# A change to a kernel

A Trainium2 kernel in raw Bass. Each change is traced through the code before it is run; then its result is given, and at the end why.

## The inputs

From the reference program:

~~~python
D_MODEL = 1024
BATCH = 1
SEQ = 512
DEPTH = 2
GRID_W = 64
N_MEM = 256
HEAD_DIM = 64
N_BRANCH = 4
BRANCH_WIDTH = D_MODEL // N_BRANCH
IN_WIDTH = 9 * BRANCH_WIDTH
RET_HEADS = BRANCH_WIDTH // HEAD_DIM
RET_CHUNK = 128
ROPE_THETA = 10000.0
POOL_WINDOWS = (2, 4, 8, 16)
POOL_GROUPS = len(POOL_WINDOWS)
POOL_GROUP_DIM = BRANCH_WIDTH // POOL_GROUPS
NA_HEADS = BRANCH_WIDTH // HEAD_DIM
NA_WIN_ROWS = 8
NA_WIN_COLS = 16
NA_QBLOCK_COLS = 16
NA_KBLOCK_COLS = 2 * NA_QBLOCK_COLS
MEM_HEADS = BRANCH_WIDTH // HEAD_DIM
FF_HIDDEN = -(-8 * D_MODEL // (3 * 256)) * 256
NEG_INF = -1e30
EPS = 1e-6
MEM_LEN = 256
NORM_EPS = 1e-6
BLOCK = 128
SWA_HEADS = 8
SWA_KV_HEADS = 2
SWA_WINDOW = 128
MLA_HEADS = 8
MLA_Q_RANK = 384
MLA_KV_RANK = 256
MLA_NOPE_DIM = 64
MLA_ROPE_DIM = 32
MLA_V_DIM = 64
A_Q = SWA_HEADS * HEAD_DIM
A_KV = SWA_KV_HEADS * HEAD_DIM
EVEN_IN = A_Q + 2 * A_KV + MLA_Q_RANK + MLA_KV_RANK + MLA_ROPE_DIM
DIL_HEADS = D_MODEL // HEAD_DIM
X_HEADS = 4
def setup_inputs(seed=0):
    out = dict(first_inputs(seed))
    for name, value in second_inputs(seed + 1).items():
        if name != "x":
            out[name + "_2"] = value
    return out
def setup_inputs(seed=0):
    import zlib
    import numpy as np
    out = dict(_drawn_inputs(seed))
    spreads = {}
    factors = {'norm_mem_g': 8.0,
     'ret_norm_g': 6.57,
     'pool_scale': 4.115,
     'na_q_norm_g': 8.0,
     'na_k_norm_g': 8.0,
     'na_rpb': 8.0,
     'mem_q_norm_g': 8.0,
     'mem_k_norm_g': 8.0,
     'norm_ffn_g': 2.91,
     'l0_mix_norm_2': 8.0,
     'l0_sinks_2': 64.0,
     'l0_q_norm_2': 8.0,
     'l0_kv_norm_2': 8.0,
     'l0_x_norm_2': 8.0,
     'l0_mem_norm_2': 8.0,
     'l0_ffn_norm_2': 8.0,
     'l1_mix_norm_2': 8.0,
     'l1_x_norm_2': 8.0,
     'l1_mem_norm_2': 8.0,
     'l1_ffn_norm_2': 25.116,
     'final_norm_2': 7.848}
    for name, (base, spread) in spreads.items():
        noise = np.random.default_rng([zlib.crc32(name.encode()), seed]).standard_normal(out[name].shape)
        drawn = base * np.exp(spread * noise) if base else spread * noise
        out[name] = __import__('jax').numpy.asarray(drawn.astype(out[name].dtype))
    for name, factor in factors.items():
        out[name] = (out[name] * factor).astype(out[name].dtype)
    return out
~~~

## The kernel

This version passes the check below. Parts that the changes do not touch are left out, as marked.

~~~python
from contextlib import ExitStack, contextmanager
import numpy as np
import concourse.bass as bass
from concourse import mybir
F32 = mybir.dt.float32
F32R = mybir.dt.float32r
I32 = mybir.dt.int32
ACT = mybir.ActivationFunctionType
ALU = mybir.AluOpType
AX_X = mybir.AxisListType.X
P = 128
D = 1024
S = 512
MEM = 256
HD = 64
KT = D // P
ST = S // P
MT = MEM // P
# ... lines 19 to 29 left out
RW, RA, RD = 4, 4, 2
# ... lines 31 to 33 left out
    at = 0
# ... lines 35 to 47 left out
def chunk_counts():
    ffn = sum(2 * g + KT for g in GROUPS)
    block1 = 24 + 5 * KT + KT + ffn
    even = 20 + KT + 16 + ffn
# ... lines 52 to 64 stand in the diff
class Counts:
    def __init__(self):
        self.n = {}
# ... lines 68 to 70 left out
    def take(self, name):
        i = self.n.get(name, 0)
        self.n[name] = i + 1
        return i
    def at(self, name, i):
        return i + 1 + CREDIT.get(name, 0) + self.loop.get(SAME.get(name, name), 0)
    def last(self, name):
        return self.at(name, self.n.get(name, 0) - 1)
# ... lines 79 to 83 left out
    def repeat(self, eng, times, per):
        first = dict(self.n)
# ... lines 86 to 100 left out
class Signalled:
    def __init__(self, ins, order):
        self.ins, self.order = ins, order
    def then_inc(self, sem, by):
        self.ins.then_inc(sem, by)
        self.order.last, self.order.item = sem, None
        self.order.count(sem)
    def release(self, pa_done, i):
        self.ins.then_inc(pa_done[i % RA], 1)
        self.order.last, self.order.item = pa_done[i % RA], i
class InOrder:
    def __init__(self, eng, counts, nc):
        self.eng, self.counts, self.last, self.item = eng, counts, None, None
        self.vector, self.scalar = nc.vector, nc.scalar
    def count(self, sem):
        given = self.counts.given
        given[sem.name] = given.get(sem.name, 0) + 1
# ... lines 118 to 120 left out
    def wait(self):
        if self.last and self.item is not None:
            self.eng.wait_ge(self.last, self.counts.bank(self.item)[1])
        elif self.last:
            c, name = self.counts, self.last.name
            self.eng.wait_ge(self.last, c.given[name] + CREDIT.get(name, 0) + c.loop.get(SAME.get(name, name), 0))
# ... lines 127 to 153 left out
class Phase:
    def __init__(self, kind, pairs, out, params=None, layer=0):
        self.kind, self.pairs, self.out, self.params, self.layer = kind, pairs, out, params or {}, layer
# ... lines 157 to 177 left out
        return p if self.kind in ("mem", "cross") else p % 2
    def key_tiles(self, i):
        if self.kind in ("dil", "mla"):
# ... lines 181 to 184 left out
    def values(self, vbuf, p, j, kt):
# ... lines 186 to 197 left out
        return vbuf[:, a:a + HD]
    def prepare(self, p):
        return [(self, p, what) for what in self.pieces()]
    def pieces(self):
        return {"dil": ("Cq", "Rq", "Ck", "Rk", "Cv", "Tv"), "cross": ()}[self.kind]
# ... lines 203 to 218 stand in the diff
        [(na, 1, "Nk"), (RET, 0, "Cq")],
        [(RET, 0, "Rq"), (RET, 0, "Ck")],
        [(RET, 0, "Rk"), (RET, 0, "Cg"), (RET, 0, "X")],
        [(RET, 1, "D")],
        [(RET, 1, "X"), (RET, 1, "Cq")],
        [(RET, 1, "Rq"), (RET, 1, "Ck")],
        [(RET, 1, "Rk"), (na, 1, "Cv")],
# ... lines 226 to 234 left out
def second(swa, mla):
    beside = [
        [(LAT, 4, "L")],
        [(swa, 1, "Cq")],
        [(swa, 1, "Rq"), (LAT, 0, "L"), (LAT, 0, "Vs")],
        [(LAT, 0, "V"), (LAT, 1, "L")],
        [(LAT, 2, "L"), (LAT, 0, "NV")],
        [(swa, 2, "Cq"), (LAT, 0, "Qs")],
        [(swa, 2, "Rq"), (swa, 3, "Cq"), (LAT, 0, "Q")],
# ... lines 244 to 271 stand in the diff
    tiles = [(ph, p, a) for ph in phases for p in range(ph.pairs) for a in range(len(ph.tiles))]
    for s in range(0, len(tiles) + 4, 2):
        if s < len(tiles):
            for what in "SN":
                for one in (s, s + 1):
                    yield (what, *tiles[one])
        for one in beside[s // 2]:
            yield ("piece", *one)
        for what, behind in (("T", 2), ("O", 4)):
# ... lines 281 to 291 left out
def schedule(ph, after=()):
# ... lines 293 to 306 left out
        for what, behind in (("T", 2), ("O", 4)):
# ... lines 308 to 310 left out
def build(nc, dram):
    ctx = ExitStack()
    with ctx:
        def sb(name, shape, dt=F32):
            return ctx.enter_context(nc.sbuf_tensor(name, shape, dt))
        def sem(name):
            return ctx.enter_context(nc.semaphore(name))
# ... lines 318 to 323 left out
        w_hi, w_lo = sb("w_hi", [P, RW, 1024], F32R), sb("w_lo", [P, RW, 1024], F32R)
# ... lines 325 to 336 left out
        vbuf = sb("vbuf", [P, 2048])
        work = sb("work", [P, 8, S])
        sm, pr, pt, sg = work[:, 0:4], work[:, 0:5], work[:, 5:7], work[:, 4:8]
        tabs = sb("tabs", [P, S])
        rope = sb("rope", [P, 4, S])
        mats = sb("mats", [P, 5, P])
        ident, blockones, ones, swap64, swap96 = (mats[:, k] for k in range(5))
        par = sb("par", [P, NCOL])
# ... lines 345 to 350 stand in the diff
        acc = qs[:, 1]
        band, band_keys, band_values = mrg[:, 5, 0:2 * P], mrg[:, 6], mrg[:, 7]
        latent_root = (qbuf[:, 3], vbuf[:, S:2 * S])
        mem_sq = b_all[:, KT + 4:KT + 8].rearrange("p a n -> p (a n)").rearrange("p (k n) -> p k n", n=MEM)
        mem_temps = (kbuf[:, 3, 0:MEM], kbuf[:, 3, MEM:2 * MEM])
        mem2_raw = vbuf[:, :].rearrange("p (k n) -> p k n", n=MEM)
        mem2_hl = tuple(m_hi[:, 4 * k:4 * k + 4].rearrange("p a n -> p (a n)").rearrange("p (k n) -> p k n", n=MEM)
# ... lines 358 to 361 left out
        early_values = mrg[:, 2:4].rearrange("p a n -> p (a n)")
        mem2_flat = mrg[:, 4:8].rearrange("p a n -> p (a n)")
        rooted_turns = sq
        rm_early, early_temps = mrg[:, 5, MEM:2 * MEM], (mrg[:, 4, 0:MEM], mrg[:, 4, MEM:2 * MEM])
# ... lines 366 to 368 left out
        turned = work[:, 7]
# ... lines 370 to 380 left out
        pa = [ctx.enter_context(nc.psum_tensor(f"pa{i}", [P, S], F32)) for i in range(RA)]
# ... lines 382 to 385 left out
        turn = sem("pool_turn")
        wsplit = sem("wsplit")
        cdone = sem("cdone")
# ... lines 389 to 393 left out
        pa_full = sem("pa_full")
        pa_done = [sem(f"pa_done{b}") for b in range(RA)]
        pd_full, pd_done = sem("pd_full"), sem("pd_done")
        sq_full, sq_used = sem("sq_full"), sem("sq_used")
# ... lines 398 to 417 left out
        rm_full = sem("rm_full")
# ... lines 419 to 432 left out
        def wait_read(eng, n, i):
            b, count = n.bank(i)
            eng.wait_ge(pa_done[b], count)
# ... lines 436 to 438 left out
        def _(sp):
            sp.dma_start(par[:], dram["par"]).then_inc(const_in, 16)
            def load(at, row):
                if at >= RR:
                    sp.wait_ge(wsplit, at - RR + 1)
                sp.dma_start(raw[:, at % RR], dram["w"][row]).then_inc(loaded[at % RR], 16)
            def load_halves(at, row, half):
# ... lines 446 to 451 stand in the diff
                    first += 1
                if last % RR:
                    straight(first, last - 1, ahead)
                    return load(last - 1, last - 1 + ahead)
                with sp.Fori(first // RR, last // RR) as i:
                    for j in range(RR):
                        sp.wait_ge(wsplit, (i - 1) * RR + j + 1)
                        sp.dma_start(raw[:, j], dram["w"][bass.ds(i * RR + j + ahead, 1)].rearrange("a p n -> (a p) n"))\
                          .then_inc(loaded[j], 16)
            load(0, FRONT[0])
            for k in range(KT):
                if k == KT // 2:
                    load(1, FRONT[1])
                sp.dma_start(x[:, k], dram["x"][:, k]).then_inc(x_in[k], 16)
            sp.dma_start(mraw, dram["mem"]).then_inc(aux_in[6], 16)
            sp.dma_start(mats[:], dram["mats"]).then_inc(mats_in, 16)
            n_front = len(FRONT)
            missing = 24 + 5 * KT - n_front
            for l in range(2):
# ... lines 471 to 487 stand in the diff
                pool.wait_ge(loaded[j % RR], (i * (RW // RR) + j // RR + 1) * 16)
                if not first:
                    pool.wait_ge(cdone, (i - 1) * RW + j + 1)
                pool.sem_inc(turn, 1)
                for at in (0, 512):
                    half = slice(at, at + 512)
                    ins = nc.gpsimd.tensor_scalar(w_hi[:, j, half], raw[:, j % RR, half], 1.0, 1.0, ALU.mult, ALU.mult)
# ... lines 495 to 511 left out
        def _(pe):
            n = Counts()
            mm = nc.tensor.matmul
            def next_chunk():
                c = n.take("cdone")
                if c:
                    pe.wait_ge(wsplit, n.at("wsplit", c))
                return c % RW
# ... lines 520 to 522 left out
            def bank_a():
                i = n.take("pa_done")
                wait_read(pe, n, i - RA)
                return pa[i % RA]
# ... lines 527 to 530 left out
            def products(out, weights, acts, first=True, last=True, hold=None, waits=None):
                k_n = len(weights)
                for k in range(k_n):
                    if waits:
                        waits(k)
# ... lines 536 to 545 left out
            H = (h_hi, h_lo)
            B = (b_hi, b_lo)
            MN = (mn_hi, mn_lo)
            EARLY = (mne_hi, mne_lo)
            def act_tile(src, k, cols=slice(None)):
                return src[0][:, k, cols], src[1][:, k, cols]
            def linear(bank, src=H, k_n=KT, k_0=0, width=S, slot=None, w_0=0, hold=None, waits=None):
                s = next_chunk() if slot is None else slot
                split, n.late_split = n.late_split, None
                inside, n.inside = n.inside, []
# ... lines 556 to 562 stand in the diff
                    if starts:
                        wait_first_chunk(k)
                    if split:
                        pe.wait_ge(split_full, split - (k_n - 1 - k))
                    elif own:
                        own(k)
                ins = products(bank[:, 0:width], [w_tile(s, w_0 + k) for k in range(k_n)],
                               [act_tile(src, k_0 + k) for k in range(k_n)], hold=hold, waits=waits)
                assert not inside
                if split and not starts:
# ... lines 573 to 578 stand in the diff
                    i = n.take("sq_used")
                    pe.wait_ge(sq_full, n.at("sq_full", i))
                    mm(bank[:, 0:width], mat, sq[:, i % 2, 0:width], start=(k == 0), stop=(k == k_n - 1))\
# ... lines 582 to 587 left out
            def stream_norm(final=False):
# ... lines 589 to 593 left out
                def sum_up():
# ... lines 595 to 597 left out
                    mm(bank[:, :], ones, pair2[:, last % 2], start=False, stop=True).then_inc(acc_used, 1)
# ... lines 599 to 602 left out
            def rot(mat):
# ... lines 604 to 606 left out
                n.take("pd_full")
                mm(bank[:, :], mat, qs[:, i], start=True, stop=True).then_inc(pd_full, 1)
                return n.take("qk_full")
# ... lines 610 to 616 stand in the diff
                n.qs_item[n.qs_n % 2] = n.n["pa_done"] - 1
                n.qs_n += 1
            def piece(ph, p, what):
                if what in ("Cq", "Ck"):
                    linear(bank_a()).then_inc(cdone, 1)
                    if ph.kind == "cross":
# ... lines 623 to 642 stand in the diff
                    linear(bank_a()).then_inc(cdone, 1)
                elif what == "Cv":
                    linear(bank_a()).then_inc(cdone, 1)
# ... lines 646 to 665 stand in the diff
                elif what == "Rr":
                    n.inside.append(lambda: rot(swap96))
                elif what in ("Qs", "Vs"):
                    pass
                elif what in ("Q", "V"):
                    k_n = 3 if what == "Q" else 2
                    bank = bank_a()
# ... lines 673 to 676 left out
                    ins.then_inc(pa_full, 1)
# ... lines 678 to 684 left out
                elif what == "U":
# ... lines 686 to 690 left out
                    for i in (2 * p, 2 * p + 1):
# ... lines 692 to 697 left out
                        if i < ST - 1:
                            n.take("pa_full")
                            ins.then_inc(pa_full, 1)
# ... lines 701 to 722 left out
                elif what == "Tv":
                    wait_read(pe, n, n.vt_item)
                    for first, last in ((0, 4), (4, 7)) if ph.kind == "na" else ((0, 4),):
                        bank = bank_a()
                        wide = HD if ph.kind == "na" else P
# ... lines 728 to 731 left out
                        ins.then_inc(pa_full, 1)
                elif what in ("Cg", "L"):
                    linear(bank_a()).then_inc(cdone, 1)
                elif what == "Cm":
                    s = next_chunk()
                    if p == 0:
                        pe.wait_ge(split_full, n.latents["NQ"])
                    for j in range(2):
# ... lines 740 to 742 left out
                        ins.then_inc(pa_full, 1)
                    linear(bank_a(), B, 2, 6, slot=s, w_0=6).then_inc(cdone, 1)
# ... lines 745 to 752 left out
            def run(steps):
                base, two = {}, []
                for what, ph, p, a in steps:
# ... lines 756 to 760 left out
                    if what == "S":
                        if a == 0:
                            if (ph.kind, p) in n.ready:
                                pe.wait_ge(qk_full, n.at("qk_full", n.ready.pop((ph.kind, p))))
# ... lines 765 to 767 left out
                            if ph.kind == "cross" and p == 0:
                                for item in n.cross_items:
                                    wait_read(pe, n, item)
# ... lines 771 to 780 left out
                    elif what == "T":
# ... lines 782 to 788 left out
                        ins.then_inc(pa_full, 1)
                    elif what == "O":
# ... lines 791 to 794 left out
                        wait_read(pe, n, base[ph.kind, p, a])
# ... lines 796 to 813 left out
            def retention():
                item = {}
                for i in range(2 * ST + 1):
                    if i < 2 * ST:
                        p, kt = divmod(i, ST)
                        if kt == 0:
                            pe.wait_ge(qk_full, n.at("qk_full", n.ready.pop(("ret", p))))
# ... lines 821 to 829 left out
                    if i >= 1:
# ... lines 831 to 833 left out
                        pe.wait_ge(pd_done, n.at("pd_done", item[i - 1, 1]))
# ... lines 835 to 857 left out
            def residual(src, k_n=KT, prepare=False, each=False):
# ... lines 859 to 864 left out
                with n.repeat(pe, 2, per):
                    for m in range(4):
                        waits = (lambda k: pe.wait_ge(split_full, split - KT + 1 + k)) if each and m == 0 else None
                        linear(bank_d(), src, k_n, hold=lambda: pe.wait_ge(split_full, split), waits=waits)\
# ... lines 869 to 871 left out
            def ffn(last=False, memory2_next=False):
                stream_norm()
                for number, g in enumerate(GROUPS):
                    def up():
                        linear(bank_a()).then_inc(cdone, 1)
                        n.take("late")
                        linear(bank_d()).then_inc(cdone, 1)
# ... lines 879 to 889 left out
                    if ends and memory2_next:
# ... lines 891 to 893 left out
                        mm(bank[:, 0:MEM], ones, mem2_flat[:, 0:MEM], start=True, stop=True).then_inc(pa_full, 1)
# ... lines 895 to 920 left out
            def memory(ph):
                steps = memory_steps(ph.pairs) if ph.layer else early_memory_steps()
                if ph.layer:
# ... lines 924 to 930 stand in the diff
                        piece(ph, m, what)
                        continue
# ... lines 933 to 948 stand in the diff
            pe.wait_ge(set_up, 1)
            for _ in range(12):
                mm(pd[0][:, 0:P], par[:, 0:P], par[:, 0:P], start=True, stop=True)
            def first_memory_root():
                bank = bank_a()
                pe.wait_ge(mem_sq_full, KT)
                for k in range(KT):
                    ins = mm(bank[:, 0:MEM], ones, mem_sq[:, k], start=(k == 0), stop=(k == KT - 1))
                n.take("pa_full")
                ins.then_inc(pa_full, 1)
            for k in range(KT):
                prepared()
            for l in range(2):
                stream_norm()
# ... lines 963 to 969 stand in the diff
                    if l == 0 and k == 3:
                        first_memory_root()
                    piece(*one)
                assert n.n.get("pd_done", 0) % RD == 0
                run(front(mem, na))
# ... lines 975 to 979 left out
            linear(bank_a()).then_inc(cdone, 1)
            note_qs()
            swa, mla = Phase("swa", 4, 0), Phase("mla", 4, 4)
# ... lines 983 to 1017 left out
        def _(act):
# ... lines 1019 to 1024 left out
            def full_a(by_chunk, sums=False):
                i = n.take("pa_done")
                if by_chunk:
                    act.wait_ge(cdone, n.last("cdone"))
                elif sums:
                    for _ in range(sums):
                        k = n.take("summed")
                    act.wait_ge(sq_used, n.at("sq_used", k))
                else:
                    act.wait_ge(pa_full, n.at("pa_full", n.take("pa_full")))
                return i
            def take_a(out, fn=ACT.Copy, by_chunk=True, view=None, **kw):
                if by_chunk:
                    n.take("cdone")
                i = full_a(by_chunk)
                src = pa[i % RA][:, :] if view is None else view(pa[i % RA])
                f(out, src, fn, **kw).release(pa_done, i)
                return i
            def square(src, width=S):
                i = n.take("sq_used")
                act.wait_ge(sq_used, n.free("sq_used", i, 2))
                f(sq[:, i % 2, 0:width], src, ACT.Square).then_inc(sq_full, 1)
            def root(out, size, width=S, k_n=1):
# ... lines 1048 to 1051 left out
                f(out, out, ACT.Exp, scale=-0.5).then_inc(rs_full, 1)
            def hi(dst, src, scale=1.0):
                n.take("split_full")
                f(dst, src, ACT.Copy, scale=scale).then_inc(hi_full, 1)
# ... lines 1056 to 1059 left out
            def exact_root(out, i, width=S, kept=mean, size=D):
# ... lines 1061 to 1065 left out
                f(out, out, ACT.Exp, scale=-0.5).then_inc(rs_full, 1)
            def root_and_square(r, r2, mean_square, scale, **kw):
# ... lines 1068 to 1070 left out
                return f(r2, r, ACT.Square, scale=1.0 if not kw else (0.5 * scale) ** 0.5).then_inc(rs_full, 1)
# ... lines 1072 to 1099 left out
            def head_root(user, width=S):
# ... lines 1101 to 1103 left out
                g = n.take("root")
                i = full_a(False, 1)
                root_and_square(pair2[:, g % 2, 0:width], head_mean[g % 2][:, 0:width], pa[i % RA][:, 0:width], 1.0 / HD,
                                bias=epst[:, 0:1])
# ... lines 1108 to 1113 stand in the diff
                    if ph.kind == "cross":
                        not_here()
                    elif ph.kind in ("na", "mem"):
                        n.take("qk_full")
                        wait_read(act, n, not_here())
                        square(qbuf[:, ph.q_slot(p, 0)] if what == "Cq" else kbuf[:, ph.k_slot(p, 0)])
                    else:
                        to_qs(scale)
                elif what == "Km":
                    n.take("qk_full")
# ... lines 1124 to 1133 stand in the diff
                    act.wait_ge(root_kept, 16)
                    act.wait_ge(dt_part, n.at("dt_part", n.take("dt")))
                    chain(f(lg[:, 1, :], lg[:, 0, :], ACT.Exp, scale=-1.0))
# ... lines 1137 to 1141 left out
                elif what in ("Cv", "Cp"):
                    not_here()
                elif what == "Cg":
                    n.silu.append(not_here())
                elif what in ("Nq", "Nk"):
                    head_root(n.take("turned"), MEM if (ph.kind, what) == ("mem", "Nk") else S)
                elif what == "Md":
                    for k, h in enumerate((h_hi, h_lo)):
# ... lines 1150 to 1160 stand in the diff
                    take_a(vbuf[:, (p % 2) * 512:(p % 2) * 512 + 512], by_chunk=False)
                elif what == "Tv":
                    at = (p % 2) * 1024
                    take_a(vbuf[:, at:at + 512], by_chunk=False)
                    take_a(vbuf[:, at + 512:at + 896], by_chunk=False, view=lambda b: b[:, 0:384])
                elif what == "L":
                    n.latents[p] = not_here()
# ... lines 1168 to 1196 left out
                elif what == "Cm":
# ... lines 1198 to 1202 left out
                    f(kbuf[0:HD, ph.k_slot(p, 0)], bank[0:HD, :], ACT.Copy).then_inc(kcopy, 1)
# ... lines 1204 to 1213 left out
            def run(steps):
                banks = 0
                for what, ph, p, a in steps:
# ... lines 1217 to 1227 left out
                    if what == "S":
# ... lines 1229 to 1235 left out
                        ins = f(pr[:, g % 5, 0:kn * P], src, ACT.Exp, bias=nm[:, g % 4:g % 4 + 1],
                                scale=1.0 if bare else -1.0, accum_out=ls[:, g % 4:g % 4 + 1])
# ... lines 1238 to 1348 left out
                for k in tiles:
                    hi(mn_hi[:, k], mraw[:, k], col(name, k))
            def memory(ph, name):
# ... lines 1352 to 1364 stand in the diff
                act.dma_start(dst, src).then_inc(s, 16)
            def load_mem(name, to=mraw):
                n.take("mem_in")
                load(to, dram[name], aux_in[6])
# ... lines 1369 to 1379 left out
            for l in range(2):
# ... lines 1381 to 1383 left out
                    for k in range(KT):
                        f(mem_sq[:, k], mraw[:, k], ACT.Square).then_inc(mem_sq_full, 1)
                    act.wait_ge(mem_sq_full, KT)
# ... lines 1387 to 1393 stand in the diff
                if l == 0:
                    act.wait_ge(rm_full, 1)
                    load(kept_root, rm_a, root_kept)
                run(front(mem, na))
                load(count, dram["count"], aux_in[3])
                load(poolw, dram["poolw"][l], aux_in[1])
# ... lines 1400 to 1410 left out
                def sines(number):
# ... lines 1412 to 1415 left out
                    if number == 1:
                        act.wait_ge(aux_in[6], 16 * n.n["mem_in"])
                        for k in range(KT):
                            f(mem2_hl[0][:, k], mem2_raw[:, k], ACT.Copy, scale=col("b0_mem", k)).then_inc(mem2_hi, 1)
                        for at in (0, 1024):
                            f(mem2_flat[:, at:at + 1024], vbuf[:, at:at + 1024], ACT.Square).then_inc(mem2_sq, 1)
# ... lines 1422 to 1433 left out
            swa, mla = Phase("swa", 4, 0), Phase("mla", 4, 4)
# ... lines 1435 to 1446 left out
            def cross_and_ffn(l):
                cross = Phase("cross", 4, 4, layer=l)
# ... lines 1449 to 1465 left out
        def _(dve):
# ... lines 1467 to 1478 left out
            def to_t(make, width=S):
                g = n.take("t_full")
                make(t[:, g % 2, 0:width]).then_inc(t_full, 1)
# ... lines 1482 to 1510 left out
            def of_memory(dst, rm):
                n.take("cdone")
                dve.wait_ge(cdone, n.last("cdone"))
                i = n.take("pa_done")
                v.tensor_tensor(dst, pa[i % RA][:, 0:MEM], rm, ALU.mult).release(pa_done, i)
# ... lines 1516 to 1540 left out
            def late_a(dst):
# ... lines 1542 to 1544 left out
                v.tensor_tensor(dst, pa[i % RA][:, :], rx[:, :], ALU.mult).then_inc(late, 1)
            def rooted(dst, grouped=False, scale=None):
# ... lines 1547 to 1549 left out
                src, root = pa[i % RA][:, :], rx[:, :]
                if grouped:
                    src, root = by_column_group(src), by_column_group(root)
# ... lines 1553 to 1575 left out
            def note_a(k=1, is_qs=False):
                for _ in range(k):
                    n.take("pa_done")
                if is_qs:
                    n.qs_item[n.qs_n % 2] = n.n["pa_done"] - 1
                    n.qs_n += 1
            def head_normed(out, gain, width=S):
# ... lines 1583 to 1587 left out
                v.scalar_tensor_tensor(out, rope[:, 3, 0:width], 1.5, out, ALU.subtract, ALU.mult).then_inc(qk_full, 1)
# ... lines 1589 to 1591 left out
            def piece(ph, p, what):
                if what in ("Cq", "Ck"):
                    if ph.kind in ("na", "mem"):
                        rooted(qbuf[:, ph.q_slot(p, 0)] if what == "Cq" else kbuf[:, ph.k_slot(p, 0)],
                               ph.kind == "na")
                    elif ph.kind == "cross":
                        rooted(qbuf[:, p], scale=float(P) ** -0.5)
                    else:
                        n.take("cdone")
                        note_a(1, True)
                elif what == "Cv":
# ... lines 1603 to 1611 stand in the diff
                elif what == "G":
                    l = n.take("rates")
                    dec = par[:, COLS[f"a{l}_decf"]:COLS[f"a{l}_decf"] + 8]
# ... lines 1615 to 1629 left out
                elif what == "Rq":
                    if ph.kind == "mla":
                        roped(qbuf[0:96, ph.q_slot(p, 0)], slice(0, 96), 2, with_root=False).then_inc(qk_full, 1)
# ... lines 1633 to 1636 left out
                elif what == "Rq2":
                    roped(qbuf[0:96, ph.q_slot(p, 1)], slice(0, 96), 2, with_root=False).then_inc(qk_full, 1)
# ... lines 1639 to 1643 left out
                elif what == "Nk":
                    wide = MEM if ph.kind == "mem" else S
                    head_normed(kbuf[:, ph.k_slot(p, 0), 0:wide], ph.params["k"], wide)
                elif what in ("Md", "Rc"):
                    pass
                elif what == "Mk":
# ... lines 1650 to 1659 stand in the diff
                    n.take("cdone")
                    note_a(1, True)
                elif what == "Rr":
                    roped(kbuf[HD:96, 0], slice(HD, 96), 2).then_inc(qk_full, 1)
                elif what in ("Qs", "Vs"):
                    pass
                elif what in ("Q", "V"):
                    note_a()
                elif what in ("NQ", "NV"):
# ... lines 1669 to 1676 left out
                    for k in tiles:
                        gain = col("b0_qn", k) if k < 3 else col("b0_kvn", k - 3)
                        one = k + up, to_t(lambda o: scaled(o, crope[:, k], gain, r)), out
# ... lines 1680 to 1710 left out
            def run(steps):
                gs = {}
                for what, ph, p, a in steps:
# ... lines 1714 to 1740 left out
                    elif what == "N":
                        g = gs[ph.kind, p, a]
                        one = slice(g % 4, g % 4 + 1)
# ... lines 1744 to 1770 left out
            def retention(l):
                first = n.n["pv_done"]
                dve.wait_ge(pv_done, n.at("pv_done", first - 1))
                for i in range(2 * ST + 1):
                    if i < 2 * ST:
# ... lines 1776 to 1779 left out
                        if i >= 2:
                            dve.wait_ge(pv_done, n.at("pv_done", first + 2 * (i - 2) + 1))
# ... lines 1782 to 1815 left out
            def pool_steps(l):
# ... lines 1817 to 1822 left out
                for m in range(2):
# ... lines 1824 to 1826 left out
                    base = lambda rows, a, b: flat(m, a, b, rows)
# ... lines 1828 to 1878 left out
            def ffn(next_name, between=None, beside=None):
                stream_norm()
                for number, g in enumerate(GROUPS):
                    def up(j):
# ... lines 1883 to 1894 left out
                        else:
                            one = bass.ds(j, 1)
# ... lines 1897 to 1940 left out
            def memory(ph, name):
                if ph.layer:
                    memory_norm(name)
                stream_norm()
# ... lines 1945 to 1954 stand in the diff
            chain(v.memset(epst[:, 1:2], 1.0))
            dve.wait_ge(const_in, 16)
            for b in range(RA):
# ... lines 1958 to 2013 left out
            for l in range(2):
# ... lines 2015 to 2018 left out
                if l:
                    dve.wait_ge(root_back, 16)
# ... lines 2021 to 2027 stand in the diff
                    piece(*one)
                run(front(mem, na))
# ... lines 2030 to 2046 left out
            swa, mla = Phase("swa", 4, 0), Phase("mla", 4, 4)
# ... lines 2048 to 2050 left out
            roped(band_keys, slice(0, P), 0, with_root=False, turns=rooted_turns).then_inc(qk_full, 1)
# ... lines 2052 to 2064 left out
            def cross_and_ffn(l):
                cross = Phase("cross", 4, 4, layer=l)
# ... lines 2067 to 2091 left out
    out, at = [], 0
# ... lines 2093 to 2101 left out
def _stream(a):
# ... lines 2103 to 2118 left out
    def cross(l):
# ... lines 2120 to 2154 left out
def _params(a):
# ... lines 2156 to 2175 left out
    row = np.arange(P)
# ... lines 2177 to 2209 left out
def _na_bias(rpb):
# ... lines 2211 to 2214 left out
    for b in range(4):
# ... lines 2216 to 2219 left out
        row = kr[None] - qr[:, None] + 7
# ... lines 2221 to 2245 left out
~~~

## The check

Each version is built for the chip and then run in the instruction-level simulator with its race detector on. The run must end, and the outputs must be finite and agree with the reference within bounds. A version can fail by a data race, a semaphore race, a deadlock, NaN or inf, wrong values, a read of memory that it has not written, or a refusal by the build. The simulator fills memory that was never written with NaN and refuses most reads of bytes that still belong to an earlier tile.

## Change 1, to the kernel above

~~~diff
--- before.py
+++ after.py
@@ -52,13 +52,13 @@
     odd = 24 + KT + 16 + ffn
     return block1, even, odd
 NCHUNK = 2 * chunk_counts()[0] + chunk_counts()[1] + chunk_counts()[2]
-FRONT = [0, 1, 7, 4, 2, 3, 5, 8, 6, 9, 10, 12, 13, 15, 16, 17, 11, 19, 14, 18, 20, 21, 24, 25, 26, 27]
+FRONT = [0, 1, 7, 4, (2, 0), (2, 1), 5, 8, 6, 9, 10, 12, 13, 15, 16, 17, 11, 19, 14, 18, 20, 21, 24, 25, 26, 27]
 for _m in range(1, KT):
     FRONT += [24 + 5 * _m + b for b in range(4)] + [23 + 5 * _m]
 FRONT.append(23 + 5 * KT)
 LAYER = chunk_counts()[0]
-SECOND = [0, 2, 1, 9, 10, 3, 6, 7, 8, 4, 5, 11, 12, 36, 32, 13, 37, 33, 14, 34, (20, 0), 15, 35, (22, 0), 16, 38,
-          (24, 0), 39, (26, 0), (20, 1), (22, 1), (24, 1), (26, 1), 28, 29, 30, 31]
+SECOND = [0, 2, 1, 9, 10, 3, 6, 7, 8, 4, 5, 11, 12, 36, 37, 13, (32, 0), (32, 1), 38, 14, (34, 0), (34, 1),
+          (20, 0), 15, 39, (22, 0), 16, (24, 0), (26, 0), (20, 1), (22, 1), (24, 1), (26, 1), 28, 29, 30, 31]
 NLOADED = NCHUNK - 2 * (24 + 5 * KT - len(FRONT)) - 3
 CREDIT = {"pd_done": RD, "sq_used": 2, "acc_part": 2, "qk_full": 2, "e_full": 0, "pv_done": 2}
 SAME = {"wsplit": "cdone", "sx_full": "acc_part", "hi_full": "split_full", "sq_full": "sq_used", "mrg_full": "mrg"}
@@ -203,16 +203,17 @@
 RET, LAT = Phase("ret", 2, 0), Phase("latents", 1, 0)
 CROSS = Phase("cross", 4, 4)
 def memory_steps(tiles):
-    return [("Cq", 0), ("Cq", 1), ("Cq", 2), ("Cq", 3), ("V", 0), ("V", 1), ("VT", 0), ("V", 2), ("VT", 1), ("V", 3),
-            ("VT", 2), ("K", 0), ("VT", 3), ("K", 1), ("K", 2), ("K", 3)]
+    return [("Cq", 0), ("Cq", 1), ("Cq", 2), ("Cq", 3), ("V", 0), ("V", 1), ("V", 2), ("V", 3),
+            ("K", 0), ("K", 1), ("K", 2), ("K", 3)]
 def early_memory_steps():
     return [("Cq", m) for m in range(4)]
-def before_front(mem, na):
+def before_front(mem, na, l):
+    turn = [(mem, 0, "Tr")] if l == 0 else []
     return [(mem, 0, "Cq"), (mem, 1, "Cq"), (na, 0, "Cq"), (mem, 0, "Nq"), (mem, 1, "Nq"), (na, 0, "Nq"),
-            (mem, 0, "Km"), (mem, 0, "Vm"), (mem, 1, "Vm"), (mem, 0, "Tm"), (mem, 0, "Nk"), (mem, 1, "Km")]
+            (mem, 0, "Km"), (mem, 0, "Vm"), *turn, (mem, 1, "Vm"), (mem, 0, "Nk"), (mem, 1, "Km")]
 def front(mem, na):
     beside = [
-        [(mem, 0, "Dl"), (mem, 1, "Tm"), (na, 0, "Ck"), (mem, 1, "Nk")],
+        [(mem, 0, "Dl"), (na, 0, "Ck"), (mem, 1, "Nk")],
         [(na, 0, "Cv"), (na, 0, "Nk")],
         [(na, 1, "Cq"), (na, 0, "Tv"), (RET, 0, "G")],
         [(na, 1, "Nq"), (na, 1, "Ck"), (RET, 0, "D")],
@@ -244,28 +245,27 @@
         [(LAT, 0, "Kr")],
         [(swa, 3, "Rq"), (LAT, 0, "U"), (CROSS, 0, "Md"), (LAT, 0, "NQ")],
         [(LAT, 1, "U"), (LAT, 1, "NQ")],
-        [(CROSS, 0, "Kx"), (LAT, 2, "NQ")],
-        [(LAT, 0, "Rr"), (CROSS, 0, "Vx"), (LAT, 3, "NQ")],
+        [(CROSS, 0, "Kx"), (LAT, 2, "NQ"), (CROSS, 0, "Tr")],
+        [(LAT, 0, "Rr"), (CROSS, 1, "Kx"), (LAT, 3, "NQ")],
         [(mla, 0, "Cm")],
-        [(mla, 0, "Rq"), (mla, 0, "Rq2"), (CROSS, 1, "Kx"), (LAT, 0, "Rc")],
-        [(CROSS, 1, "Vx"), (CROSS, 0, "Tx")],
-        [(mla, 1, "Cm"), (CROSS, 1, "Tx")],
+        [(mla, 0, "Rq"), (mla, 0, "Rq2"), (CROSS, 0, "Vx"), (CROSS, 1, "Vx"), (LAT, 0, "Rc")],
+        [(CROSS, 2, "Kx")],
+        [(mla, 1, "Cm")],
         [],
-        [(mla, 1, "Rq"), (mla, 1, "Rq2"), (CROSS, 2, "Vx")],
-        [(LAT, 0, "A"), (CROSS, 2, "Tx")],
+        [(mla, 1, "Rq"), (mla, 1, "Rq2"), (CROSS, 2, "Vx"), (CROSS, 3, "Vx")],
+        [(LAT, 0, "A")],
         [(LAT, 1, "A")],
         [(mla, 2, "Cm")],
-        [(mla, 2, "Rq"), (mla, 2, "Rq2"), (CROSS, 3, "Vx")],
-        [(LAT, 2, "A"), (CROSS, 3, "Tx")],
+        [(mla, 2, "Rq"), (mla, 2, "Rq2"), (CROSS, 3, "Kx")],
+        [(LAT, 2, "A")],
         [(LAT, 3, "A")],
         [(mla, 3, "Cm")],
-        [(mla, 3, "Rq"), (mla, 3, "Rq2"), (CROSS, 2, "Kx")],
-        [(LAT, 4, "A")],
+        [(mla, 3, "Rq"), (mla, 3, "Rq2"), (LAT, 4, "A")],
         [(LAT, 5, "A")],
-        [(CROSS, 3, "Kx"), (CROSS, 0, "Mk")],
-        [(LAT, 6, "A")],
+        [],
+        [(LAT, 6, "A"), (CROSS, 0, "Mk")],
         [(LAT, 7, "A")],
-        [], [], [],
+        [], [], [], [],
     ]
     return one_run((swa, mla), beside)
 def one_run(phases, beside):
@@ -345,6 +345,7 @@
         epst = sb("epst", [P, 2])
         nm, ls, rl, es = (sb(n, [P, 4]) for n in ("nm", "ls", "rl", "es"))
         lg = sb("lg", [P, 5, 8])
+        rm_cols = sb("rm_cols", [P, 2, MT])
         sgain = sb("sgain", [P, 4])
         rm_a, rm_x = vbuf[:, 2048 - MEM:2048], rope[:, 2, 0:MEM]
         nsink = sb("nsink", [P, 8])
@@ -446,6 +447,11 @@
                 sp.wait_ge(wsplit, at - RR + 1)
                 part = dram["w"][row:row + 2, :, 512 * half:512 * half + 512].rearrange("a p n -> p a n")
                 sp.dma_start(raw[:, at % RR].rearrange("p (a n) -> p a n", a=2), part).then_inc(loaded[at % RR], 16)
+            def load_any(at, base, row):
+                if isinstance(row, int):
+                    load(at, base + row)
+                else:
+                    load_halves(at, base + row[0], row[1])
             def straight(first, last, ahead):
                 if first % RR:
                     load(first, first + ahead)
@@ -471,17 +477,19 @@
                 begin = l * (LAYER - missing)
                 for k, row in enumerate(FRONT):
                     if l or k >= RR:
-                        load(begin + k, l * LAYER + row)
+                        load_any(begin + k, l * LAYER, row)
                     if l == 0 and k == RR:
                         sp.dma_start(rope[:, 0:2], dram["rope1"]).then_inc(rope_in, 16)
                 straight(begin + n_front, (l + 1) * (LAYER - missing), (l + 1) * missing)
             begin = 2 * (LAYER - missing)
             for k, row in enumerate(SECOND):
-                if isinstance(row, int):
-                    load(begin + k, 2 * LAYER + row)
-                else:
-                    load_halves(begin + k, 2 * LAYER + row[0], row[1])
-            straight(begin + len(SECOND), NLOADED, 2 * missing + 3)
+                load_any(begin + k, 2 * LAYER, row)
+            ahead = 2 * missing + 3
+            values = NCHUNK - (chunk_counts()[2] - 24 - KT) + 4
+            straight(begin + len(SECOND), values - ahead, ahead)
+            for c in range(4):
+                load_halves(values - ahead + c, values + 2 * (c // 2), c % 2)
+            straight(values - ahead + 4, NLOADED, ahead)
         @block.gpsimd
         def _(pool):
             def split(i, j, first):
@@ -556,7 +564,7 @@
                 starts = n.n["cdone"] == 1
                 own = waits
                 def waits(k):
-                    if inside and k in (3, 5):
+                    if inside and k in ((3, 5) if k_n == KT else (1, 3)):
                         turn = inside.pop(0)
                         if turn:
                             turn()
@@ -573,6 +581,30 @@
                     n.sum_up()
                 return ins
             n.late_split, n.inside = None, []
+            def values_of_memory(c, memory, waits=None):
+                s = next_chunk()
+                if c % 2 == 0:
+                    n.value_bank = bank_a()
+                inside, n.inside = n.inside, []
+                for k in range(KT // 2):
+                    for i in range(MT):
+                        at = slice(P * i, P * i + P)
+                        mh, ml = (m[:, KT // 2 * (c % 2) + k, at] for m in memory)
+                        for e, (a, b) in enumerate(((mh, w_hi), (mh, w_lo), (ml, w_hi))):
+                            weights = b[:, s].rearrange("p (a k n) -> p k a n", a=2, n=P)[:, k]
+                            ins = mm(n.value_bank[:, 2 * P * i:2 * P * i + 2 * P], a, weights,
+                                     start=(c % 2 == 0 and k == 0 and i == 0 and e == 0),
+                                     stop=(c % 2 == 1 and k == KT // 2 - 1 and i == MT - 1 and e == 2))
+                    if inside and k in (1, 2):
+                        inside.pop(0)()
+                assert not inside
+                ins.then_inc(cdone, 1)
+            def turn_root(root):
+                bank = bank_a()
+                n.take("pa_full")
+                for i in range(MT):
+                    ins = nc.tensor.transpose(bank[:, P * i:P * i + P], root[:, P * i:P * i + P], ident)
+                ins.then_inc(pa_full, 1)
             def square_sum(k_n, mat, width=S, bank=None):
                 bank = bank or bank_a()
                 for k in range(k_n):
@@ -610,7 +642,6 @@
             n.qs_item = [0, 0]
             n.qs_n = 0
             n.ready = {}
-            n.vm_item = {}
             n.cross_items = []
             n.latents = {}
             def note_qs():
@@ -623,20 +654,17 @@
                         n.cross_items = n.cross_items[-7:] + [n.n["pa_done"] - 1]
                     elif ph.kind not in ("na", "mem"):
                         note_qs()
-                elif what in ("Km", "Vm"):
+                elif what == "Km":
                     bank = bank_a()
-                    if (what, p) == ("Km", 0):
+                    if p == 0:
                         pe.wait_ge(split_full, n.last("split_full"))
                     linear(bank, MN, width=MEM).then_inc(cdone, 1)
-                    n.vm_item[p] = n.n["pa_done"] - 1 if what == "Vm" else n.vm_item.get(p)
-                elif what == "Tm":
-                    bank = bank_a()
-                    n.take("pa_full")
-                    wait_read(pe, n, n.vm_item[p])
-                    for i in range(MT):
-                        ins = nc.tensor.transpose(bank[:, P * i:P * i + P],
-                                                  turned[:, MEM * p + P * i:MEM * p + P * i + P], ident)
-                    ins.then_inc(pa_full, 1)
+                elif what == "Vm":
+                    values_of_memory(p, MN)
+                elif what == "Tr":
+                    if ph.kind == "mem":
+                        pe.wait_ge(rm_full, 1)
+                    turn_root(rm_a if ph.kind == "mem" else rm_early)
                 elif what in ("D", "X", "Dl", "G"):
                     pass
                 elif what in ("Cp", "Z"):
@@ -646,20 +674,13 @@
                     n.vt_item = n.n["pa_done"] - 1
                 elif what in ("Md", "Mk", "Rc"):
                     pass
-                elif what in ("Kx", "Vx"):
+                elif what == "Kx":
                     bank = bank_a()
-                    if (what, p) == ("Kx", 0):
+                    if p == 0:
                         pe.wait_ge(mem2_back, 32)
                     linear(bank, EARLY, width=MEM).then_inc(cdone, 1)
-                    n.vm_item[p] = n.n["pa_done"] - 1 if what == "Vx" else n.vm_item.get(p)
-                elif what == "Tx":
-                    bank = bank_a()
-                    n.take("pa_full")
-                    wait_read(pe, n, n.vm_item[p])
-                    at = MEM * (p % 2)
-                    for i in range(MT):
-                        ins = nc.tensor.transpose(bank[:, P * i:P * i + P], turned[:, at + P * i:at + P * i + P], ident)
-                    ins.then_inc(pa_full, 1)
+                elif what == "Vx":
+                    values_of_memory(p, EARLY)
                 elif what == "Kr":
                     linear(bank_a()).then_inc(cdone, 1)
                     note_qs()
@@ -924,7 +945,6 @@
                     for m in range(KT):
                         n.take("split_full")
                 split = n.last("split_full")
-                item = {}
                 n.cross_items.clear()
                 for what, m in steps:
                     if what == "Cq":
@@ -933,16 +953,7 @@
                     if (what, m) == ("V", 0):
                         pe.wait_ge(split_full, split)
                     if what == "V":
-                        linear(bank_a(), MN, width=MEM).then_inc(cdone, 1)
-                        item[m] = n.n["pa_done"] - 1
-                    elif what == "VT":
-                        bank = bank_a()
-                        n.take("pa_full")
-                        wait_read(pe, n, item[m])
-                        for i in range(MT):
-                            ins = nc.tensor.transpose(bank[:, P * i:P * i + P], work[:, 4 + m % 2, P * i:P * i + P],
-                                                      ident)
-                        ins.then_inc(pa_full, 1)
+                        values_of_memory(m, MN)
                     else:
                         linear(bank_a(), MN, width=MEM).then_inc(cdone, 1)
                         n.cross_items = n.cross_items[-7:] + [n.n["pa_done"] - 1]
@@ -963,7 +974,7 @@
                 for m in range(KT):
                     n.take("split_full")
                 mem, na = Phase("mem", 2, 6), Phase("na", 2, 4)
-                for k, one in enumerate(before_front(mem, na)):
+                for k, one in enumerate(before_front(mem, na, l)):
                     if l == 0 and k == 2:
                         pe.wait_ge(mats_in, 16)
                         n.sum_up()
@@ -1108,6 +1119,16 @@
             def not_here():
                 n.take("cdone")
                 return n.take("pa_done")
+            def values_of_memory(c, out, wide, which, first=0):
+                n.take("cdone")
+                if c % 2 == 0:
+                    return
+                i = full_a(True)
+                for k in range(MT):
+                    at = first + wide * k + P * (c - 1)
+                    ins = f(out[:, at:at + 2 * P], pa[i % RA][:, 2 * P * k:2 * P * k + 2 * P], ACT.Copy,
+                            scale=rm_cols[:, which, k:k + 1])
+                ins.release(pa_done, i)
             def piece(ph, p, what):
                 if what in ("Cq", "Ck"):
                     scale = {"dil": 0.125, "swa": 0.125}.get(ph.kind, 1.0) if what == "Cq" else 1.0
@@ -1124,10 +1145,10 @@
                     wait_read(act, n, not_here())
                     square(kbuf[:, p, 0:MEM], MEM)
                 elif what == "Vm":
-                    not_here()
-                elif what == "Tm":
-                    take_a(vbuf[:, 1024:1024 + MT * 256].rearrange("p (i c) -> p i c", i=MT)[:, :, p * P:p * P + P],
-                           by_chunk=False, view=lambda b: b[:, 0:MT * P].rearrange("p (i c) -> p i c", i=MT))
+                    values_of_memory(p, vbuf, 2 * P, 0, first=1024)
+                elif what == "Tr":
+                    take_a(rm_cols[:, int(ph.kind == "cross")], by_chunk=False,
+                           view=lambda b: b[:, 0:MT * P].rearrange("p (i c) -> p c i", i=MT)[:, 0])
                 elif what == "Dl":
                     load(distance, dram["delta"], aux_in[2])
                 elif what == "G":
@@ -1150,11 +1171,10 @@
                         load(h[:, 0:4].bitcast(F32), kept_mem2[k], mem2_back)
                 elif what == "Mk":
                     pass
-                elif what in ("Kx", "Vx"):
+                elif what == "Kx":
                     not_here()
-                elif what == "Tx":
-                    take_a(early_values.rearrange("p (i c) -> p i c", i=MT)[:, :, p * P:p * P + P],
-                           by_chunk=False, view=lambda b: b[:, 0:MT * P].rearrange("p (i c) -> p i c", i=MT))
+                elif what == "Vx":
+                    values_of_memory(p, early_values, 4 * P, 1)
                 elif what == "Tv" and ph.kind == "swa":
                     take_a(band_values, by_chunk=False)
                 elif what == "Tv" and ph.kind != "na":
@@ -1352,13 +1372,11 @@
                 if ph.layer:
                     memory_norm(name)
                 stream_norm()
-                wide = ph.pairs * P
                 for what, m in memory_steps(ph.pairs) if ph.layer else early_memory_steps():
                     if what == "Cq":
                         piece(ph, m, what)
-                    elif what == "VT":
-                        take_a(vbuf[:, 0:MT * wide].rearrange("p (i c) -> p i c", i=MT)[:, :, m * P:m * P + P],
-                               by_chunk=False, view=lambda b: b[:, 0:MT * P].rearrange("p (i c) -> p i c", i=MT))
+                    elif what == "V":
+                        values_of_memory(m, vbuf, 4 * P, 1)
                     else:
                         not_here()
             def load(dst, src, s):
@@ -1387,7 +1405,7 @@
                 act.wait_ge(split_full, n.last("split_full"))
                 load(nabias[:], dram["nabias"][l], aux_in[0])
                 mem, na = Phase("mem", 2, 6), Phase("na", 2, 4)
-                for k, one in enumerate(before_front(mem, na)):
+                for k, one in enumerate(before_front(mem, na, l)):
                     if l == 0 and k == 3:
                         exact_root(rm_a, full_a(False), MEM, kept=mem_temps[0])
                     piece(*one)
@@ -1603,9 +1621,10 @@
                     rooted(turned, ph.kind == "na")
                 elif what == "Km":
                     of_memory(kbuf[:, p, 0:MEM], rm_a)
-                elif what == "Vm":
-                    of_memory(turned[:, MEM * p:MEM * p + MEM], rm_a)
-                elif what == "Tm":
+                elif what in ("Vm", "Vx"):
+                    n.take("cdone")
+                    note_a(p % 2)
+                elif what == "Tr":
                     note_a()
                 elif what in ("Dl", "X"):
                     pass
@@ -1650,10 +1669,6 @@
                     chain(v.tensor_copy(rm_x, rm_early))
                 elif what == "Kx":
                     of_memory(early_keys[:, p], rm_early)
-                elif what == "Vx":
-                    of_memory(turned[:, MEM * (p % 2):MEM * (p % 2) + MEM], rm_early)
-                elif what == "Tx":
-                    note_a()
                 elif what == "L":
                     rooted(crope[:, p])
                 elif what == "Kr":
@@ -1945,10 +1960,9 @@
                 for what, m in memory_steps(ph.pairs) if ph.layer else early_memory_steps():
                     if what == "Cq":
                         piece(ph, m, what)
-                    elif what == "VT":
-                        note_a()
                     elif what == "V":
-                        of_memory(work[:, 4 + m % 2, 0:MEM], rm_x)
+                        n.take("cdone")
+                        note_a(m % 2)
                     else:
                         of_memory(kbuf[:, m, 0:MEM], rm_x)
             chain(v.memset(epst[:, 0:1], EPS))
@@ -2021,7 +2035,7 @@
                 mem = Phase("mem", 2, 6, {"q": sgain[:, 2 * l + 1:2 * l + 2], "k": col(f"a{l}_mk")})
                 na = Phase("na", 2, 4, {"q": sgain[:, 2 * l:2 * l + 1], "k": col(f"a{l}_nak")}, l)
                 n.pool, n.pool_item = pool_steps(l), []
-                for k, one in enumerate(before_front(mem, na)):
+                for k, one in enumerate(before_front(mem, na, l)):
                     if l == 0 and k == 3:
                         note_a()
                         exact_root(rm_a, MEM, kept=mem_temps[0], step=mem_temps[1], end=rm_full)
~~~

### Trace

1. The hunks in order.
 - `FRONT`, `SECOND`: value rows become half-row pairs `(2,0),(2,1)`, `(32,0)`, and so on, in a new order.
 - Step lists: `VT`, `Tm`, `Tx` leave, `Tr` arrives. In `before_front`, `Tr` appears only for `l == 0`, between the two `Vm` entries.
 - `beside` is reshuffled.
 - `rm_cols [P, 2, MT]` is new in SBUF.
 - Sync queue: `load_any`, and a new tail with four half loads.
 - `linear`: `inside` positions depend on `k_n`.
 - PE: `values_of_memory` uses one `pa` bank for two chunks; `turn_root` takes one `pa` bank and `pa_full`. `Km`, `Vm`, `Tr`, `Kx`, `Vx` and the layer's `V` are reworked.
 - ACT: `values_of_memory` scales by `rm_cols`; `Tr` fills `rm_cols`.
 - DVE: only notes items for `Vm`, `Vx`, `V`, `Tr`.

2. Do the chunk streams still match their consumers? `FRONT` was 4, 2, 3, 5 for Km0, Vm0, Vm1, Km1, and is now 4, (2,0), (2,1), 5. `load_halves` takes rows 2 and 3 and 512 columns each, so each chunk has four k-tiles of two column tiles. `SECOND` held 37 entries and holds 37: 13 entries up to 12, then nine up to `(34,1)`, seven up to `(26,0)`, and eight more. Consumers run Kx0=36, Kx1=37, Cm0=13, Vx0 and Vx1 = (32,0),(32,1), Kx2=38, Cm1=14, Vx2 and Vx3 = (34,·), A0=(20,0), Cm2=15, Kx3=39, A2=(22,0), Cm3=16, A4=(24,0), A6=(26,0). They agree, with even `A` steps taking chunks as before.

3. The tail of the sync stream: `chunk_counts()[2] - 24 - KT` is 16+ffn, so `values` is the start of the last cross phase plus 4, just after its four `Cq` rows. Four half loads cover rows values..values+3, and `straight` resumes at the position after them. Positions use row minus `ahead` throughout, which closes this. The tail of `beside` had nine entries and has nine.

4. Is the value product legal and properly accumulated? `b[:, s].rearrange("p (a k n) -> p k a n", a=2, n=P)[:, k]` is [128, 2, 128], 256 moving columns; the stationary operand is [128, 128]. Output columns are 256*i to 256*i+255, at most 512 fp32, one bank. Only c even, k=0, i=0, e=0 has `start`. The Trainium skill's PSUM page says that first flag clears the written bits of the whole bank over the quadrants, so the first i=1 matmul overwrites and later ones add. All 128 partitions are written. No second `start` hits that bank in the pair. The maths is closed.

5. Does the transposed root give a per-memory scale? The ones-matmul makes every row of `rm_a` equal, so the transpose has the root of memory p in column 0 of each 128 block. ACT's view `"p (i c) -> p c i"`, `[:, 0]` is [128, 2], matching `rm_cols[:, which]`. PE waits `rm_full` at 1 before the first transpose, and DVE produces it at k==3 of the same list, earlier than `Tr` at k==8. No cycle arises there.

6. Do the three engines number the `pa` items alike? Let X be the next `pa` item when `(mem, 0, "Vm")` is reached, l=0.
 - PE: Vm0 executes `n.value_bank = bank_a()`, item X. `Tr` runs `turn_root`, `bank = bank_a()`, item X+1. Vm1 takes no bank and keeps writing into pa[X % 4]. The next `bank_a()` is X+2.
 - ACT: Vm0 does `n.take("cdone")` and returns since c % 2 == 0; no `pa_done` is taken. `Tr` calls `take_a(..., by_chunk=False)`, whose `full_a` does `i = n.take("pa_done")`, giving X. Vm1 gives X+1.
 - DVE: `note_a(0)`, `note_a()`, `note_a(1)`, the same order as ACT.
 Totals agree at X+2 on all three, so nothing later drifts, but the assignment within the pair is exchanged.

7. Can a line repair the exchange? `src = pa[i % RA][:, :]` goes by ACT's item, with the view applied to `pa[i % RA]`. `take_a` and `full_a` are printed whole, and `Tr` passes no other bank. None does.

8. Follow the consequence. With X % 4 called b, PE fills pa[b] with half of the sums, writes the transposes to pa[b+1 mod 4], and increments `pa_full`. ACT, on that increment, reads columns 0 and 128 of pa[b]. PE's next step, Vm1, does `next_chunk()`, which waits on `wsplit` only, then issues matmuls into the same pa[b] from column 0. Could `wsplit` imply ACT's read? It is the split of a weight chunk, fed by `loaded` and `cdone` on the pool side in the printed lines; it carries no `pa_done`. `values_of_memory` has no `wait_read` for odd c. So ACT's read and PE's accumulating writes to one bank, all quadrants, are unordered. The PSUM page states that such a pair on one bank and quadrant collides.

9. Other effects of the same exchange. ACT stores raw partial sums as `rm_cols[:, 0]`. At Vm1 it waits `cdone`, then reads pa[b+1], which holds the transposed root in its first 256 columns and older contents in the rest. So the values in `vbuf` would be wrong too. Its early release of item X also permits reuse accounting for a bank whose true reader never comes.

10. Is the same pattern elsewhere? For l=1 `turn` is empty, so Vm0 and Vm1 are adjacent in pool-item terms. In `second`, `(CROSS, 0, "Tr")` precedes Vx0, and Vx0/Vx1 and Vx2/Vx3 stand side by side in one entry. In the last cross phase V0..V3 are consecutive. Those pairs number consistently: even c takes the item on PE, odd c on ACT and DVE, with nothing between.

11. The `inside` change: a value chunk pops at k 1 and 2, calling without the `if turn` test. What precedes it in the queue depends partly on lines left out, so no verdict rests there. `rm_cols` adds 16 bytes per partition, negligible.

12. Weighing: step 8 happens on every schedule, at the first layer, before any output. Wrong values follow from steps 8 and 9, but the unordered PSUM access comes first and the race detector is on. The forecast is a data race on the `pa` bank between ACT's `Tr` read and PE's second value half.

Verdict before the run: it fails with a data race (chance of passing: 4 in 100).

### Result

The version failed with a data race.

~~~text
PsumBankConflict: PSUM bank conflict (core 0): Activation READ(pa1) and the earlier PE WRITE(pa1) both use PSUM bank 1, partitions 0-31, and nothing orders them: the earlier instruction is PE instruction #171 and engine Activation is only synchronized with PE instructions through #147.
Prior Instruction I-869 :  PE Matmult out=[dt.float32@pa1_set+256:[[512, 128], [1, 256]]] in=[dt.float32r@w_hi_set+1408:[[4096, 128], [512, 2], [1, 128]], dt.float32r@b_lo_set+1920:[[4096, 128], [1, 128]]] start_tensor_calc=False stop_tensor_calc=True tile_size=(128, 128) tile_position=(0, 0)  update:S[cdone]++1
Current Instruction I-14859 : ACT Activation wait:S[sq_full]>=4 out=[dt.float32@rm_cols_set:[[4, 128], [1, 2]]] in=[dt.float32@pa1_set:[[512, 128], [128, 2]], 0, 1, 0] func=ActivationFunctionType.Copy  update:S[pa_done1]++1
~~~

## Trying a fix

Steps 6 and 8 found it: ACT's Tr reads pa1 at columns 0 and 128, PE #171 is Vm1's last product, and #147 is the second transpose. The repair must keep Tr outside the Vm pair; its position in `before_front` is the only faulty line.

~~~diff
--- before.py
+++ after.py
@@ -211,5 +211,5 @@
     turn = [(mem, 0, "Tr")] if l == 0 else []
     return [(mem, 0, "Cq"), (mem, 1, "Cq"), (na, 0, "Cq"), (mem, 0, "Nq"), (mem, 1, "Nq"), (na, 0, "Nq"),
-            (mem, 0, "Km"), (mem, 0, "Vm"), *turn, (mem, 1, "Vm"), (mem, 0, "Nk"), (mem, 1, "Km")]
+            (mem, 0, "Km"), *turn, (mem, 0, "Vm"), (mem, 1, "Vm"), (mem, 0, "Nk"), (mem, 1, "Km")]
 def front(mem, na):
     beside = [
~~~

All three engines now give Tr item X and the value pair X+1, so `pa_full` guards the bank that ACT reads, and `rm_cols` is filled before Vm1. PE still waits for `rm_full`, which DVE signals earlier in the list, so no cycle appears. Chunk order and space stay the same. The remaining risk is a later fault, such as an unordered use of `rm_early` or of the reshuffled cross values, that this first error hid. Chance of passing: 85 in 100.

The patched version passed the check.

The pass confirms that moving `*turn` cures the fault; the patched version was not run on a chip. "The only faulty line" is too strong: ACT and DVE still number the value pair at its odd half (`if c % 2 == 0: return`, `note_a(p % 2)`, `note_a(m % 2)`), the other place to mend. The patch gives up the transposes' place between the two value halves, and PE waits for `rm_full` before `Vm0`.

## Why change 1 failed

The rule is that two engines may not use one PSUM bank and quadrant unless something orders them; the check's message states it. Here the waits guard the bank that ACT reads only if PE and ACT give it the same item; with `Tr` between the halves, PE took the value item at `Vm0`, but ACT and DVE took theirs at `Vm1`. Before the change each value chunk took its own bank, and PE, ACT and DVE each took the item in that same step, so `cdone` and `pa_full` guarded the bank that was read.

A chip would be harmed: the Trainium skill's PSUM page says such overlap raises `PSUM_COLLISION` and spoils reads. Even without overlap, `rm_cols` would receive value sums and the value reads the transpose bank (not run).

The trace in hindsight. The forecast was right. Steps 6 to 8 decided it: the item sequences of PE, ACT and DVE, then the absence of any wait between ACT's `Tr` read and the second value half. The result settles b as 1. Step 2 (`A` chunks), step 3 (layout of the last cross phase) and step 11 (the `inside` queue) rested partly on left-out lines; the patched version keeps all three, and its simulator pass supports them. The wrong values of step 9 come from the same exchange, which the patched version does not have. They were not seen in a run, since the conflict stopped the check first.

To carry over. When one PSUM bank is kept open over two steps and another step takes a bank between them, write out the item number that each engine takes at every step: equal totals at the end do not show that each reader has the bank its producer wrote.
